# A change to a kernel

A Trainium2 kernel in Tile for eight cores. Each change is traced through the code before it is run; then its result is given, and at the end why.

## The inputs

From the reference program:

~~~python
D_MODEL = 1024
BATCH = 1
SEQ = 512
DEPTH = 1
A_HEADS = 8
A_HEAD_DIM = 64
A_WIDTH = A_HEADS * A_HEAD_DIM
MOBA_BLOCK = 256
MOBA_TOPK = 3
MOBA_QCHUNK = 32
ROPE_THETA = 10000.0
B_HEADS = 4
B_HEAD_DIM = 128
B_WIDTH = B_HEADS * B_HEAD_DIM
MLSTM_CHUNK = 64
CONV_WIDTH = 4
D_FF = ((8 * D_MODEL + 3 * 256 - 1) // (3 * 256)) * 256
NORM_EPS = 1e-6
IN_SIZES = [A_WIDTH, A_WIDTH, A_WIDTH,
            2 * B_WIDTH,
            B_WIDTH, B_WIDTH,
            B_HEADS, B_HEADS,
            D_MODEL, D_MODEL]
IN_WIDTH = sum(IN_SIZES)
IN_SPLITS = [int(s) for s in np.cumsum(IN_SIZES)[:-1]]
kernel_name = "moba_mlstm_gated_hybrid"
_drawn_inputs = setup_float32
def setup_float32(seed: int = 0) -> dict:
    key = jax.random.key(0)
    ks = jax.random.split(key, 16)
    nrm = jax.random.normal
    f32 = jnp.float32
    return {
        "x": nrm(ks[0], (BATCH, SEQ, D_MODEL), f32),
        "norm_mix_g": 1.0 + 0.02 * nrm(ks[1], (DEPTH, D_MODEL), f32),
        "w_in": nrm(ks[2], (DEPTH, D_MODEL, IN_WIDTH), f32) * D_MODEL ** -0.5,
        "conv_w": nrm(ks[3], (DEPTH, CONV_WIDTH, 2 * B_WIDTH), f32) * CONV_WIDTH ** -0.5,
        "b_igate": 0.1 * nrm(ks[4], (DEPTH, B_HEADS), f32),
        "b_fgate": jnp.linspace(3.0, 6.0, B_HEADS, dtype=f32)[None, :] + 0.1 * nrm(ks[5], (DEPTH, B_HEADS), f32),
        "mlstm_norm_g": 1.0 + 0.02 * nrm(ks[6], (DEPTH, B_WIDTH), f32),
        "w_proj_a": nrm(ks[7], (DEPTH, A_WIDTH, D_MODEL), f32) * A_WIDTH ** -0.5,
        "w_proj_b": nrm(ks[8], (DEPTH, B_WIDTH, D_MODEL), f32) * B_WIDTH ** -0.5,
        "w_out": nrm(ks[9], (DEPTH, D_MODEL, D_MODEL), f32) * D_MODEL ** -0.5,
        "norm_ffn_g": 1.0 + 0.02 * nrm(ks[10], (DEPTH, D_MODEL), f32),
        "w_gate_up": nrm(ks[11], (DEPTH, D_MODEL, 2 * D_FF), f32) * D_MODEL ** -0.5,
        "w_down": nrm(ks[12], (DEPTH, D_FF, D_MODEL), f32) * D_FF ** -0.5,
        "norm_final_g": 1.0 + 0.02 * nrm(ks[13], (D_MODEL,), f32),
    }
def setup_float32(seed=0):
    import zlib
    import numpy as np
    out = dict(_drawn_inputs(seed))
    spreads = {}
    factors = {'norm_mix_g': 4.548,
     'b_igate': 64.0,
     'mlstm_norm_g': 21.373,
     'norm_ffn_g': 4.1,
     'norm_final_g': 7.515}
    for name, (base, spread) in spreads.items():
        noise = np.random.default_rng([zlib.crc32(name.encode()), seed]).standard_normal(out[name].shape)
        drawn = base * np.exp(spread * noise) if base else spread * noise
        out[name] = __import__('jax').numpy.asarray(drawn.astype(out[name].dtype))
    for name, factor in factors.items():
        out[name] = (out[name] * factor).astype(out[name].dtype)
    return out
def setup_inputs():
    return {k: jnp.asarray(v).astype(jnp.bfloat16) for k, v in setup_float32(0).items()}
~~~

## The kernel

This version passes the check below. Lines that stand in the diff are not repeated here, as marked.

~~~python
import ml_dtypes
import numpy as np
import concourse.bass as bass
from concourse import mybir
F32 = mybir.dt.float32
BF = mybir.dt.bfloat16
ACT = mybir.ActivationFunctionType
ALU = mybir.AluOpType
AX = mybir.AxisListType
EPS = 1e-6
GROUPS = [list(range(8))]
def input_shard_spec():
    r8 = ("core_a", "core_b", "hbm")
    r4 = ("core_a", "core_b")
    return {
        "b_igate": (None, r4),
        "b_fgate": (None, r4),
        "mlstm_norm_g": (None, r8),
        "w_down": (None, r8, None),
    }
def _tables():
    r = np.arange(128)
    half = 32
    inv = 10000.0 ** (-np.arange(half, dtype=np.float64) / half)
# ... lines 25 to 42 stand in the diff
    V, S, G, PE = nc.vector, nc.scalar, nc.gpsimd, nc.tensor
    tab_bf, tab_f = _tables()
    cbf_d = nc.inline_tensor(tab_bf, name="tab_bf")
    cf_d = nc.inline_tensor(tab_f, name="tab_f")
    ENG = mybir.EngineType
    with tc.sbuf_pool(name="sb", bufs=1) as sb, tc.sbuf_pool(name="tmp", bufs=5) as tmp, \
            tc.psum_pool(name="ps", bufs=8) as pp, \
            tc.manual_schedule(engines={ENG.PE, ENG.DVE, ENG.Activation, ENG.Pool, ENG.SP}):
        def tf(name, shape=(128, 512)):
            return tmp.tile(list(shape), F32, name=name, tag="f")
        def tl(name, shape, dt=BF):
            return sb.tile(shape, dt, name=name)
        def ps(name, shape=(128, 512), dt=F32):
            return pp.tile(list(shape), dt, name=name, tag="p")
        Ya = tl("Ya", [64, 8, 64])
        Yb = tl("Yb", [64, 8, 66])
        Gt = tl("Gt", [128, 8, 2, 64])
# ... lines 60 to 83 stand in the diff
        w1 = tl("w1", [128, 8, 194])
        wqk = tl("wqk", [128, 8, 128])
        wqb = tl("wqb", [128, 8, 128])
# ... lines 87 to 115 stand in the diff
        wb = tl("wb", [128, 4, 1024])
        wo = tl("wo", [128, 8, 1024])
        Wa = ins["w_proj_a"][0].rearrange("(k p) c -> p k c", p=128)
# ... lines 119 to 124 stand in the diff
            for j in range(4):
                ld(xo[h * 64 + j * 16:h * 64 + (j + 1) * 16],
# ... lines 127 to 140 stand in the diff
        WG = ins["w_gate_up"][0].rearrange("(k p) c -> p k c", p=128)
        ld(wg[:], WG[:, :, bass.ds(pid * 352, 352)])
# ... lines 143 to 165 stand in the diff
            sems=13,
        ) as cc:
            s_ya, s_yb, s_g, s_ua, s_ub = cc.sems[:5]
            s_r, s_o = cc.sems[5:9], cc.sems[9:13]
            def a2a_rows(dst, src, sem):
                n = cc.remote_dma_broadcast_einops(dst, src, remote_sem=sem,
# ... lines 172 to 229 stand in the diff
            V.scalar_tensor_tensor(nab[:], xf[:], -1.0, xf[:], op0=ALU.mult, op1=ALU.min)
            ef = tl("ef", [128, 4], F32)
# ... lines 232 to 285 stand in the diff
            for j in range(4):
# ... lines 287 to 331 stand in the diff
                n = 512 - 128 * j
                mp = ps("mp")
                PE.matmul(mp[:, 0:n], kb[:, j * 128:(j + 1) * 128], qb[:, 128 * j:], start=True, stop=True)
# ... lines 335 to 340 stand in the diff
                          start=True, stop=True)
            fm = tl("fm", [128, 4], F32)
            V.tensor_tensor(fm[:], Mcp[:, 0:4], Fs[:], ALU.add)
            V.tensor_scalar(fm[:], fm[:], -85.0, None, op0=ALU.max)
            flo = tl("flo", [128, 4], F32)
            S.activation(flo[:], fm[:], ACT.Exp, scale=-1.0)
# ... lines 347 to 355 stand in the diff
                V.tensor_tensor(zg[:], z[:], rb[:], ALU.mult)
                tg = tf(f"tg{i}")
                S.activation(tg[:], zg[:], ACT.Tanh, scale=0.5)
# ... lines 359 to 389 stand in the diff
                    PE.transpose(t[:, f], src(f), idb[0:64, 0:64])
# ... lines 391 to 400 stand in the diff
                        cc_ = 4 * hf + c
# ... lines 402 to 414 stand in the diff
            G.tensor_tensor(rsb_[:], sqb[:], mhalf[0:64], ALU.pow)
            ybn = tl("ybn", [64, 4, 2, 64])
# ... lines 417 to 442 stand in the diff
                          start=True, stop=True)
            gf = tl("gf", [128, 8], F32)
            G.tensor_copy(gf[:], gf16[:])
            us = [tl(f"u2{h}", [128, 4, 64]) for h in range(2)]
            for h in range(2):
                V.tensor_tensor(us[h][:], up[:, :, h],
                                gf[:, 4 * h:4 * h + 4].unsqueeze(2).to_broadcast([128, 4, 64]), ALU.mult)
                s = (s_ua, s_ub)[h]
                n = cc.remote_dma_broadcast_einops(Uf[h][:], us[h][:].rearrange("c k t -> c (k t)"), remote_sem=s,
# ... lines 452 to 458 stand in the diff
                    for q in range(4):
                        nc.sync.dma_start(
                            out=h1r[h * 64 + q * 16:h * 64 + (q + 1) * 16, j],
                            in_=h1[h * 64 + j * 16:h * 64 + (j + 1) * 16, q * 128:(q + 1) * 128])
            sizes = [128, 128, 96]
            gu = []
            for c in range(3):
                for w in (wg, wu):
                    gu.append((w, c, ps("gu")))
            for h in range(2):
                for w, c, z in gu:
                    for k in range(4):
                        PE.matmul(z[0:sizes[c]], w[:, 4 * h + k, c * 128:c * 128 + sizes[c]],
                                  Uf[h][:, :, k * 64:(k + 1) * 64], start=(h == 0 and k == 0),
                                  stop=(h == 1 and k == 3))
            hT = []
            for c in range(3):
                n = sizes[c]
                sg = tf(f"sg{c}")
                S.activation(sg[0:n], gu[2 * c][2][0:n], ACT.Silu)
                a = tl(f"hT{c}", [128, 4, 8, 16])
                V.tensor_tensor(a[0:n].rearrange("c j s p -> c s j p"),
# ... lines 481 to 506 stand in the diff
                                                   remote_sem=s_o[j], repeat="R (q p) n -> S (R p) q n",
# ... lines 508 to 520 stand in the diff
~~~

## The check

Each version is built for the chip and then run in the instruction-level simulator with its race detector on. The run must end, and the outputs must be finite and agree with the reference within bounds. A version can fail by a data race, a semaphore race, a deadlock, NaN or inf, wrong values, a read of memory that it has not written, or a refusal by the build. The simulator fills memory that was never written with NaN and refuses most reads of bytes that still belong to an earlier tile. Tile gives a tile its slot at its first write; tiles of one tag take their slots in the order in which the code first writes them, while other ready work may be reordered; a deadlock over slots is found when the kernel is built.

## Change 1, to the kernel above

~~~diff
--- before.py
+++ after.py
@@ -25,18 +25,12 @@
     ang = np.arange(512, dtype=np.float64)[None, :] * inv[r % 32][:, None]
     cos = np.cos(ang)
     sin = np.sin(ang) * np.where((r % 64) < 32, 1.0, -1.0)[:, None]
-    ident = np.eye(128)
-    mask = np.where(r[None, :] > r[:, None], -1e30, 0.0)
-    sel = np.zeros((128, 4, 64))
-    m = np.arange(64)
-    for i in range(2):
-        sel[i * 64 + m, i, m] = 1.0
-        sel[i * 64 + (m + 32) % 64, 2 + i, m] = 1.0
-    bf = np.concatenate([ident, mask, sel.reshape(128, 256), cos, sin], axis=1)
-    tri = (r[:, None] <= r[None, :]).astype(np.float32)
+    swap = np.zeros((128, 128))
+    swap[(r // 64) * 64 + (r + 32) % 64, r] = 1.0
+    bf = np.concatenate([swap, cos, sin], axis=1)
     both = (r[:, None] % 64 == r[None, :] % 64).astype(np.float32)
     both16 = (r[:, None] % 16 == r[None, :] % 16).astype(np.float32)
-    f = np.concatenate([ident, tri, np.ones((128, 128)), both, both16], axis=1)
+    f = np.concatenate([both, both16], axis=1)
     return bf.astype(ml_dtypes.bfloat16), f.astype(np.float32)
 def kernel(tc, ins, outs):
     nc = tc.nc
@@ -60,24 +54,15 @@
         Uf = [tl("Ufa", [128, 8, 256]), tl("Ufb", [128, 8, 256])]
         Acc = [tl(f"Acc{j}", [128, 8, 128]) for j in range(4)]
         OutT = [tl(f"OutT{j}", [128, 1024]) for j in range(4)]
-        S.preload_act_table_set("natural_log_exp_and_others")
         x_sb = tl("x_sb", [128, 4, 1024])
         xv = ins["x"][0].rearrange("(j p) c -> p j c", p=128)
-        cbf = tl("cbf", [128, 1536])
-        cf = tl("cf", [128, 512], F32)
+        for q in range(4):
+            nc.scalar.dma_start(out=x_sb[:, :, q * 256:(q + 1) * 256], in_=xv[:, :, q * 256:(q + 1) * 256])
+        S.preload_act_table_set("natural_log_exp_and_others")
         gm16 = tl("gm16", [128, 8])
-        idb = tl("idb", [128, 128])
-        G.memset(idb[:], 1.0)
-        G.affine_select(out=idb[:], in_=idb[:], pattern=[[-1, 128]], compare_op=ALU.is_equal,
-                        fill=0.0, base=0, channel_multiplier=1)
-        for j in range(4):
-            nc.scalar.dma_start(out=x_sb[:, j], in_=xv[:, j])
-            if j == 0:
-                nc.scalar.dma_start(out=gm16[:], in_=ins["norm_mix_g"][0].rearrange("(k p) -> p k", p=128))
-        ident, mask = idb[:], cbf[:, 128:256]
-        sel = cbf[:, 256:512].rearrange("p (a m) -> p a m", a=4)
-        cosT, sinT = cbf[:, 512:1024], cbf[:, 1024:1536]
-        identf, trif, onesf, bothf = (cf[:, i * 128:(i + 1) * 128] for i in range(4))
+        def ld(dst, src):
+            nc.sync.dma_start(out=dst, in_=src)
+        ld(gm16[:], ins["norm_mix_g"][0].rearrange("(k p) -> p k", p=128))
         pid = nc.sync.partition_id()
         hd = pid // 2
         W = ins["w_in"][0].rearrange("(k p) c -> p k c", p=128)
@@ -87,29 +72,22 @@
         wkb = tl("wkb", [128, 8, 128])
         wga = tl("wga", [128, 8, 128])
         wgb = tl("wgb", [128, 8, 128])
-        def ld(dst, src):
-            nc.sync.dma_start(out=dst, in_=src)
-        ld(wqk[:, :, 0:64], W[:, :, bass.ds(pid * 64, 64)])
-        ld(wqk[:, :, 64:128], W[:, :, bass.ds(pid * 64 + 512, 64)])
-        ld(cf[:], cf_d[:, 0:512])
-        ld(w1[:, :, 192:193], W[:, :, bass.ds(hd + 3584, 1)])
-        ld(w1[:, :, 193:194], W[:, :, bass.ds(hd + 3588, 1)])
         ld(w1[:, :, 0:64], W[:, :, bass.ds(pid * 64 + 1024, 64)])
         ld(w1[:, :, 64:128], W[:, :, bass.ds(pid * 64 + 2560, 64)])
         ld(w1[:, :, 128:192], W[:, :, bass.ds(pid * 64 + 3072, 64)])
-        ld(cbf[:, 512:1536], cbf_d[:, 512:1536])
-        ld(cbf[:, 0:512], cbf_d[:, 0:512])
+        ld(w1[:, :, 192:193], W[:, :, bass.ds(hd + 3584, 1)])
+        ld(w1[:, :, 193:194], W[:, :, bass.ds(hd + 3588, 1)])
         ld(wqb[:], W[:, :, bass.ds(hd * 128 + 1536, 128)])
+        ld(wkb[:], W[:, :, bass.ds(hd * 128 + 2048, 128)])
         cw16 = tl("cw16", [128, 2, 4])
         CW = ins["conv_w"][0].rearrange("w c -> c w")
         ld(cw16[:, 0], CW[bass.ds(hd * 128, 128)])
         ld(cw16[:, 1], CW[bass.ds(hd * 128 + 512, 128)])
-        ld(wkb[:], W[:, :, bass.ds(hd * 128 + 2048, 128)])
-        bif16 = tl("bif16", [128, 2])
-        gml16 = tl("gml16", [128, 64])
-        nc.gpsimd.dma_start(out=bif16[:, 0:1], in_=ins["b_igate"][0].partition_broadcast(128))
-        nc.gpsimd.dma_start(out=bif16[:, 1:2], in_=ins["b_fgate"][0].partition_broadcast(128))
-        nc.gpsimd.dma_start(out=gml16[:], in_=ins["mlstm_norm_g"][0].partition_broadcast(128))
+        ld(wqk[:, :, 0:64], W[:, :, bass.ds(pid * 64, 64)])
+        ld(wqk[:, :, 64:128], W[:, :, bass.ds(pid * 64 + 512, 64)])
+        cbf = tl("cbf", [128, 1152])
+        ld(cbf[:], cbf_d[:])
+        swap, cosT, sinT = cbf[:, 0:128], cbf[:, 128:640], cbf[:, 640:1152]
         ld(wga[:], W[:, :, bass.ds(pid * 128 + 3592, 128)])
         ld(wgb[:], W[:, :, bass.ds(pid * 128 + 4616, 128)])
         wa = tl("wa", [128, 4, 1024])
@@ -119,6 +97,8 @@
         Wb = ins["w_proj_b"][0].rearrange("(k p) c -> p k c", p=128)
         Wo = ins["w_out"][0].rearrange("(k p) c -> p k c", p=128)
         for k in range(0, 4, 2):
+            ld(wb[:, k:k + 2], Wb[:, k:k + 2])
+        for k in range(0, 4, 2):
             ld(wa[:, k:k + 2], Wa[:, k:k + 2])
         xo = tl("xo", [128, 512])
         for h in range(2):
@@ -127,14 +107,6 @@
                    ins["x"][0][bass.ds(pid * 16 + j * 128, 16), h * 512:(h + 1) * 512])
         for k in range(0, 8, 2):
             ld(wo[:, k:k + 2], Wo[:, k:k + 2])
-        for k in range(0, 4, 2):
-            ld(wb[:, k:k + 2], Wb[:, k:k + 2])
-        gf16 = tl("gf16", [128, 8])
-        ld(gf16[:], ins["norm_ffn_g"][0].rearrange("(k p) -> p k", p=128))
-        gl16 = tl("gl16", [128, 128])
-        for q in range(8):
-            nc.sync.dma_start(out=gl16[q * 16:(q + 1) * 16],
-                              in_=ins["norm_final_g"][q * 128:(q + 1) * 128].partition_broadcast(16))
         wg = tl("wg", [128, 8, 352])
         wu = tl("wu", [128, 8, 352])
         wd = tl("wd", [128, 3, 1024])
@@ -143,23 +115,56 @@
         ld(wu[:], WG[:, :, bass.ds(pid * 352 + 2816, 352)])
         ld(wd[:, 0:2], ins["w_down"][0][0:256].rearrange("(k p) c -> p k c", p=128))
         ld(wd[0:96, 2], ins["w_down"][0][256:352])
+        idb = tl("idb", [128, 128])
+        G.memset(idb[:], 1.0)
+        G.affine_select(out=idb[:], in_=idb[:], pattern=[[-1, 128]], compare_op=ALU.is_equal,
+                        fill=0.0, base=0, channel_multiplier=1)
+        ident = idb[:]
+        wrm = tl("wrm", [128, 512])
+        V.memset(wrm[:], 0.0)
         zer = tl("zer", [128, 512], F32)
-        G.memset(zer[:], 0.0)
+        V.memset(zer[:], 0.0)
+        onesf = tl("onesf", [128, 128], F32)
+        V.memset(onesf[:], 1.0)
+        zps = [tl(f"zp{i}", [128, 515]) for i in range(2)]
+        for z in zps:
+            V.memset(z[:, 0:3], 0.0)
+        vab = tl("vab", [128, 4, 2, 65])
+        V.memset(vab[:], 1.0)
+        bif16 = tl("bif16", [128, 2])
+        gml16 = tl("gml16", [128, 64])
+        nc.gpsimd.dma_start(out=bif16[:, 0:1], in_=ins["b_igate"][0].partition_broadcast(128))
+        nc.gpsimd.dma_start(out=bif16[:, 1:2], in_=ins["b_fgate"][0].partition_broadcast(128))
+        nc.gpsimd.dma_start(out=gml16[:], in_=ins["mlstm_norm_g"][0].partition_broadcast(128))
+        epsc = tl("epsc", [128, 1], F32)
+        G.memset(epsc[:], EPS)
         mhalf = tl("mhalf", [128, 4], F32)
         G.memset(mhalf[:], -0.5)
-        epsc = tl("epsc", [128, 1], F32)
-        G.memset(epsc[:], EPS)
-        vab = tl("vab", [128, 4, 130])
-        G.memset(vab[:], 1.0)
-        zps = [tl(f"zp{i}", [128, 515]) for i in range(2)]
-        for z in zps:
-            G.memset(z[:, 0:3], 0.0)
+        identf = tl("identf", [128, 128], F32)
+        G.tensor_copy(identf[:], idb[:])
+        trif = tl("trif", [128, 128], F32)
+        G.memset(trif[:], 1.0)
+        G.affine_select(out=trif[:], in_=trif[:], pattern=[[1, 128]], compare_op=ALU.is_ge,
+                        fill=0.0, base=0, channel_multiplier=-1)
+        mask = tl("mask", [128, 128])
+        G.memset(mask[:], 0.0)
+        G.affine_select(out=mask[:], in_=mask[:], pattern=[[-1, 128]], compare_op=ALU.is_ge,
+                        fill=-1e30, base=0, channel_multiplier=1)
         bif = tl("bif", [128, 2], F32)
         G.tensor_copy(bif[:], bif16[:])
         gml = tl("gml", [128, 64], F32)
         G.tensor_scalar(gml[:], gml16[:], 0.5, None, op0=ALU.mult)
         gm = tl("gm", [128, 8], F32)
         V.tensor_copy(gm[:], gm16[:])
+        gf16 = tl("gf16", [128, 8])
+        gl16 = tl("gl16", [128, 128])
+        cf = tl("cf", [128, 256], F32)
+        bothf, cf16 = cf[:, 0:128], cf[:, 128:256]
+        G.dma_start(out=gf16[:], in_=ins["norm_ffn_g"][0].rearrange("(k p) -> p k", p=128))
+        G.dma_start(out=cf[:], in_=cf_d[:])
+        for q in range(8):
+            G.dma_start(out=gl16[q * 16:(q + 1) * 16],
+                        in_=ins["norm_final_g"][q * 128:(q + 1) * 128].partition_broadcast(16))
         with tc.collective(
             replica_groups=GROUPS,
             shared_outs=[Ya[:], Yb[:], Gt[:], Uf[0][:], Uf[1][:]] + [a[:] for a in Acc] + [o[:] for o in OutT],
@@ -172,58 +177,55 @@
                                                    rearrange="R (S p) j f -> S (j p) R f",
                                                    sizes=dict(S=8, p=16))
                 cc.wait_inc(sem, n, acquire=[dst])
+            wm = ps("wm")
+            for _ in range(6):
+                PE.matmul(wm[:], ident, wrm[:], start=True, stop=True)
             uT = tl("uT", [128, 8, 512])
-            ssq = tl("ssq", [128, 4], F32)
-            junk = tl("junk", [128, 1024])
-            for j in range(4):
-                tp = ps("tp", (128, 8, 128), BF)
-                for k in range(8):
-                    PE.transpose(tp[:, k], x_sb[:, j, k * 128:(k + 1) * 128], ident)
-                for q in range(2):
-                    V.tensor_tensor(
-                        uT[:, 4 * q:4 * q + 4, j * 128:(j + 1) * 128], tp[:, 4 * q:4 * q + 4],
-                        gm[:, 4 * q:4 * q + 4].unsqueeze(2).to_broadcast([128, 4, 128]), ALU.mult)
-                S.activation(junk[:], x_sb[:, j], ACT.Square, accum_out=ssq[:, j:j + 1])
+            ssq = tl("ssq", [128, 2, 4], F32)
+            junk = tl("junk", [128, 512])
+            for q in range(4):
+                tp = ps("tp", (128, 2, 512), BF)
+                for i in range(2):
+                    k = 2 * q + i
+                    for j in range(4):
+                        PE.transpose(tp[:, i, j * 128:(j + 1) * 128], x_sb[:, j, k * 128:(k + 1) * 128], ident)
+                    V.tensor_scalar(uT[:, k], tp[:, i], gm[:, k:k + 1], None, op0=ALU.mult)
+                if q % 2:
+                    for j in range(4):
+                        S.activation(junk[:], x_sb[:, j, (q // 2) * 512:(q // 2 + 1) * 512], ACT.Square,
+                                     accum_out=ssq[:, q // 2, j:j + 1])
+            sst = tl("sst", [128, 4], F32)
+            G.tensor_tensor(sst[:], ssq[:, 0], ssq[:, 1], ALU.add)
             lnx = tl("lnx", [128, 4], F32)
             rs = tl("rs", [128, 4], F32)
-            S.activation(lnx[:], ssq[:], ACT.Ln, scale=1.0 / 1024, bias=epsc[:])
+            S.activation(lnx[:], sst[:], ACT.Ln, scale=1.0 / 1024, bias=epsc[:])
             S.activation(rs[:], lnx[:], ACT.Exp, scale=-0.5)
+            rs8 = tl("rs8", [128, 4], F32)
+            G.tensor_scalar(rs8[:], rs[:], 0.125, None, op0=ALU.mult)
+            rsh = tl("rsh", [128, 4], F32)
+            G.tensor_scalar(rsh[:], rs[:], 0.5, None, op0=ALU.mult)
+            dg = tl("dg", [128, 8, 128])
+            G.tensor_tensor(dg[:], ident.unsqueeze(1).to_broadcast([128, 8, 128]),
+                            cw16[:].rearrange("p a b -> p (a b)").unsqueeze(2).to_broadcast([128, 8, 128]), ALU.mult)
             def proj(w):
                 z = ps("z")
                 for k in range(8):
                     PE.matmul(z[:], w[:, k], uT[:, k], start=(k == 0), stop=(k == 7))
                 return z
-            zqk = proj(wqk)
-            rbp = ps("rbp")
-            for j in range(4):
-                PE.matmul(rbp[:, j * 128:(j + 1) * 128], rs[:, j:j + 1].to_broadcast([128, 128]), identf,
-                          start=True, stop=True)
-            rb = tl("rb", [128, 512], F32)
-            S.copy(rb[:], rbp[:])
-            cosr = tl("cosr", [128, 512], F32)
-            sinr = tl("sinr", [128, 512], F32)
-            V.tensor_tensor(cosr[:], cosT, rbp[:], ALU.mult)
-            V.tensor_tensor(sinr[:], sinT, rbp[:], ALU.mult)
             zif = tl("zif", [128, 4, 2], F32)
-            ot = tl("ot", [128, 4, 64], F32)
-            ra = tl("ra", [128, 512])
-            rbb = tl("rbb", [128, 512])
             g1s = [ps("g1", (128, 2, 256)) for _ in range(2)]
             for j in range(4):
                 for k in range(8):
                     PE.matmul(g1s[j // 2][:, j % 2, 0:194], uT[:, k, j * 128:(j + 1) * 128], w1[:, k],
                               start=(k == 0), stop=(k == 7))
+            rbp = ps("rbp")
+            for j in range(4):
+                PE.matmul(rbp[:, j * 128:(j + 1) * 128], rs[:, j:j + 1].to_broadcast([128, 128]), identf[:],
+                          start=True, stop=True)
             for b in range(2):
                 rsb = rs[:, 2 * b:2 * b + 2].unsqueeze(2)
                 V.tensor_tensor(zif[:, 2 * b:2 * b + 2], g1s[b][:, :, 192:194],
                                 rsb.to_broadcast([128, 2, 2]), ALU.mult)
-                if b == 0:
-                    V.tensor_tensor(ra[:], zqk[:], cosr[:], ALU.mult)
-                    V.tensor_tensor(rbb[:], zqk[:], sinr[:], ALU.mult)
-            rps = [ps("rp"), ps("rp")]
-            for i in range(2):
-                PE.matmul(rps[i][0:64], sel[:, i], ra[:], start=True, stop=False)
-                PE.matmul(rps[i][0:64], sel[:, 2 + i], rbb[:], start=False, stop=True)
             xf = tl("xf", [128, 4], F32)
             V.tensor_scalar(xf[:], zif[:, :, 1], bif[:, 1:2], None, op0=ALU.add)
             nab = tl("nab", [128, 4], F32)
@@ -232,54 +234,38 @@
             S.activation(ef[:], nab[:], ACT.Exp)
             l1 = tl("l1", [128, 4], F32)
             S.activation(l1[:], ef[:], ACT.Ln, bias=1.0)
+            rb = tl("rb", [128, 512], F32)
+            S.copy(rb[:], rbp[:])
             S.preload_act_table_set("exp_and_others")
-            qT = tl("qT", [64, 512])
-            kT = tl("kT", [64, 512])
-            S.activation(qT[:], rps[0][0:64], ACT.Copy, scale=0.125)
-            for b in range(2):
-                rsb = rs[:, 2 * b:2 * b + 2].unsqueeze(2)
-                V.tensor_tensor(vab[:, 2 * b:2 * b + 2, 0:64], g1s[b][:, :, 0:64],
-                                rsb.to_broadcast([128, 2, 64]), ALU.mult)
+            def vevac(b):
+                rsb = rs[:, 2 * b:2 * b + 2].unsqueeze(2).unsqueeze(3)
+                V.tensor_tensor(vab[:, 2 * b:2 * b + 2, :, 0:64],
+                                g1s[b][:, :, 0:128].rearrange("p j (a d) -> p j a d", a=2),
+                                rsb.to_broadcast([128, 2, 2, 64]), ALU.mult)
+            vevac(0)
             lf = tl("lf", [128, 4], F32)
             V.scalar_tensor_tensor(lf[:], xf[:], 0.0, l1[:], op0=ALU.min, op1=ALU.subtract)
             inc = tl("inc", [128, 4], F32)
             V.tensor_tensor_scan(inc[:], onesf[:, 0:4], lf[:], 0.0, op0=ALU.mult, op1=ALU.add)
-            V.tensor_copy(kT[:], rps[1][0:64])
-            for b in range(2):
-                rsb = rs[:, 2 * b:2 * b + 2].unsqueeze(2)
-                V.tensor_tensor(vab[:, 2 * b:2 * b + 2, 65:129], g1s[b][:, :, 64:128],
-                                rsb.to_broadcast([128, 2, 64]), ALU.mult)
-                V.tensor_tensor(ot[:, 2 * b:2 * b + 2], g1s[b][:, :, 128:192],
-                                rsb.to_broadcast([128, 2, 64]), ALU.mult)
-            zqb = proj(wqb)
             Fp = ps("Fp")
-            PE.matmul(Fp[:, 0:4], trif, lf[:], start=True, stop=False)
-            PE.matmul(Fp[:, 1:4], onesf, inc[:, 0:3], start=False, stop=True)
+            PE.matmul(Fp[:, 0:4], trif[:], lf[:], start=True, stop=False)
+            PE.matmul(Fp[:, 1:4], onesf[:], inc[:, 0:3], start=False, stop=True)
             Fs = tl("Fs", [128, 4], F32)
             V.tensor_copy(Fs[:], Fp[:, 0:4])
             aa = tl("aa", [128, 4], F32)
             V.scalar_tensor_tensor(aa[:], zif[:, :, 0], bif[:, 0:1], Fs[:], op0=ALU.add, op1=ALU.subtract)
-            dg = tl("dg", [128, 8, 128])
-            V.tensor_tensor(dg[:], ident.unsqueeze(1).to_broadcast([128, 8, 128]),
-                            cw16[:].rearrange("p a b -> p (a b)").unsqueeze(2).to_broadcast([128, 8, 128]), ALU.mult)
+            vevac(1)
+            og = tl("og", [128, 4, 64], F32)
+            for j in range(4):
+                S.activation(og[:, j], g1s[j // 2][:, j % 2, 128:192], ACT.Tanh, scale=rsh[:, j:j + 1])
+            G.tensor_scalar(og[:], og[:], 1.0, None, op0=ALU.add)
+            G.tensor_tensor(og[:], og[:], gml[:].unsqueeze(1).to_broadcast([128, 4, 64]), ALU.mult)
+            zqb = proj(wqb)
             V.tensor_tensor(zps[0][:, 3:515], zqb[:], rb[:], ALU.mult)
-            nmx = tl("nmx", [128, 4], F32)
-            sps, Ps = [], []
-            for j in range(4):
-                n = (j + 1) * 128
-                sp = ps("sp")
-                PE.matmul(sp[:, 0:n], qT[:, j * 128:n], kT[:, 0:n], start=True, stop=False)
-                PE.matmul(sp[:, j * 128:n], ident, mask, start=False, stop=True)
-                V.reduce_max(nmx[:, j:j + 1], sp[:, 0:n], axis=AX.X, negate=True)
-                P = tl(f"P{j}", [128, n])
-                S.activation(P[:], sp[:, 0:n], ACT.Exp, bias=nmx[:, j:j + 1])
-                Ps.append(P)
-            zkb = proj(wkb)
             abp = ps("abp")
             for j in range(4):
-                PE.matmul(abp[:, j * 128:(j + 1) * 128], aa[:, j:j + 1].to_broadcast([128, 128]), identf,
+                PE.matmul(abp[:, j * 128:(j + 1) * 128], aa[:, j:j + 1].to_broadcast([128, 128]), identf[:],
                           start=True, stop=True)
-            V.tensor_tensor(zps[1][:, 3:515], zkb[:], rb[:], ALU.mult)
             Mb = tl("Mb", [128, 512], F32)
             V.tensor_tensor_scan(Mb[:], zer[:], abp[:], 0.0, op0=ALU.max, op1=ALU.max)
             Wm = []
@@ -287,45 +273,22 @@
                 w = tl(f"Wm{j}", [128, 512 - 128 * j], F32)
                 G.affine_select(out=w[:], in_=Mb[:, 128 * j:], pattern=[[1, 512 - 128 * j]],
                                 compare_op=ALU.is_ge, fill=1e30, base=0, channel_multiplier=-1)
+                S.activation(w[:], w[:], ACT.Exp, scale=-1.0, bias=aa[:, j:j + 1])
                 Wm.append(w)
+            zkb = proj(wkb)
+            V.tensor_tensor(zps[1][:, 3:515], zkb[:], rb[:], ALU.mult)
             def conv(i):
                 c = ps("cv")
                 for t in range(4):
                     PE.matmul(c[:], dg[:, 4 * i + t], zps[i][:, t:t + 512], start=(t == 0), stop=(t == 3))
                 th = tf(f"th{i}")
                 S.activation(th[:], c[:], ACT.Tanh, scale=0.5)
-                return c, th
-            def silu(i, c, th):
                 o = tl(f"qkb{i}", [128, 512])
                 V.scalar_tensor_tensor(o[:], th[:], 1.0, c[:], op0=ALU.add, op1=ALU.mult)
                 return o
-            c0 = conv(0)
-            PT = tl("PT", [128, 4, 512])
-            for j in range(4):
-                pt = ps("pt", (128, 4, 128), BF)
-                for s in range(j + 1):
-                    PE.transpose(pt[:, s], Ps[j][:, s * 128:(s + 1) * 128], ident)
-                V.tensor_copy(PT[:, 0:j + 1, j * 128:(j + 1) * 128], pt[:, 0:j + 1])
-            c1 = conv(1)
-            qb = silu(0, *c0)
-            kb = silu(1, *c1)
-            for j in range(4):
-                S.activation(Wm[j][:], Wm[j][:], ACT.Exp, scale=-1.0, bias=aa[:, j:j + 1])
-            og = tl("og", [128, 4, 64], F32)
-            S.activation(og[:], ot[:], ACT.Tanh, scale=0.5)
-            G.tensor_scalar(og[:], og[:], 1.0, None, op0=ALU.add)
-            G.tensor_tensor(og[:], og[:], gml[:].unsqueeze(1).to_broadcast([128, 4, 64]), ALU.mult)
-            zga = proj(wga)
-            yp = ps("yp", (128, 4, 128))
-            for j in range(4):
-                for s in range(j + 1):
-                    PE.matmul(yp[:, j, 0:65], PT[:, s, j * 128:(j + 1) * 128], vab[:, s, 0:65],
-                              start=(s == 0), stop=(s == j))
-            ry = tl("ry", [128, 4, 1], F32)
-            V.reciprocal(ry[:], yp[:, :, 64:65])
-            ya = tl("ya", [128, 4, 64])
-            V.tensor_tensor(ya[:], yp[:, :, 0:64], ry[:].to_broadcast([128, 4, 64]), ALU.mult)
-            a2a_rows(Ya[:], ya[:], s_ya)
+            qb = conv(0)
+            kb = conv(1)
+            zqk = proj(wqk)
             csc = 0.25 * 128 ** -0.5
             Pm = []
             for j in range(4):
@@ -335,6 +298,10 @@
                 p = tl(f"Pm{j}", [128, n])
                 V.scalar_tensor_tensor(p[:], mp[:, 0:n], csc, Wm[j][:], op0=ALU.mult, op1=ALU.mult)
                 Pm.append(p)
+            ra = tl("ra", [128, 512])
+            rbb = tl("rbb", [128, 512])
+            V.tensor_tensor(ra[:], zqk[:], cosT, ALU.mult)
+            V.tensor_tensor(rbb[:], zqk[:], sinT, ALU.mult)
             Mcp = ps("Mcp")
             for j in range(4):
                 PE.matmul(Mcp[:, j:j + 1], Mb[0:1, j * 128:(j + 1) * 128], onesf[0:1, 0:1],
@@ -347,9 +314,31 @@
             np_ = ps("np", (128, 4, 128))
             for j in range(4):
                 for s in range(j + 1):
-                    PE.matmul(np_[:, j, 0:65], Pm[s][:, (j - s) * 128:(j - s + 1) * 128], vab[:, s, 65:130],
+                    PE.matmul(np_[:, j, 0:65], Pm[s][:, (j - s) * 128:(j - s + 1) * 128], vab[:, s, 1],
                               start=(s == 0), stop=(s == j))
-            zgb = proj(wgb)
+            rp = ps("rp")
+            PE.matmul(rp[:], ident, ra[:], start=True, stop=False)
+            PE.matmul(rp[:], swap, rbb[:], start=False, stop=True)
+            den = tl("den", [128, 4, 1], F32)
+            V.tensor_tensor(den[:], np_[:, :, 64:65], flo[:].unsqueeze(2), ALU.max)
+            V.scalar_tensor_tensor(den[:], np_[:, :, 64:65], -1.0, den[:], op0=ALU.mult, op1=ALU.max)
+            rd = tl("rd", [128, 4, 1], F32)
+            V.reciprocal(rd[:], den[:])
+            hb = tl("hb", [128, 4, 64], F32)
+            V.tensor_tensor(hb[:], np_[:, :, 0:64], rd[:].to_broadcast([128, 4, 64]), ALU.mult)
+            qT = tl("qT", [64, 512])
+            kT = tl("kT", [64, 512])
+            S.copy(qT[:], rp[0:64])
+            V.tensor_tensor(kT[:], rp[64:128], rb[64:128], ALU.mult)
+            hss = tl("hss", [128, 4, 1], F32)
+            for j in range(4):
+                S.activation(junk[:, 0:64], hb[:, j], ACT.Square, scale=128 ** -0.5, accum_out=hss[:, j])
+            yb = tl("yb", [128, 4, 66])
+            V.tensor_tensor(yb[:, :, 0:64], hb[:], og[:], ALU.mult)
+            V.tensor_scalar(yb[:, :, 64:65], hss[:], EPS / 2, None, op0=ALU.add)
+            V.scalar_tensor_tensor(yb[:, :, 65:66], hss[:], EPS / 2, yb[:, :, 64:65], op0=ALU.add, op1=ALU.subtract)
+            a2a_rows(Yb[:], yb[:], s_yb)
+            zga = proj(wga)
             gt = tl("gt", [128, 8, 2, 64])
             def gate(i, z):
                 zg = tf(f"zg{i}")
@@ -359,31 +348,46 @@
                 G.tensor_scalar(gt[:, :, i].rearrange("c s (j p) -> c j s p", j=4),
                                 tg[:].rearrange("c (j s p) -> c j s p", j=4, s=8),
                                 0.5, 0.5, op0=ALU.mult, op1=ALU.add)
-            den = tl("den", [128, 4, 1], F32)
-            V.tensor_copy(den[:], np_[:, :, 64:65])
-            V.scalar_tensor_tensor(den[:], den[:], -1.0, den[:], op0=ALU.mult, op1=ALU.max)
-            V.tensor_tensor(den[:], den[:], flo[:].unsqueeze(2), ALU.max)
-            rd = tl("rd", [128, 4, 1], F32)
-            V.reciprocal(rd[:], den[:])
-            hb = tl("hb", [128, 4, 64], F32)
-            V.tensor_tensor(hb[:], np_[:, :, 0:64], rd[:].to_broadcast([128, 4, 64]), ALU.mult)
-            yb = tl("yb", [128, 4, 66])
-            hsq = tl("hsq", [128, 4, 64], F32)
-            V.tensor_tensor(hsq[:], hb[:], hb[:], ALU.mult)
-            hss = tl("hss", [128, 4], F32)
-            V.reduce_sum(hss[:], hsq[:], axis=AX.X)
-            V.tensor_scalar(hss[:], hss[:], 1.0 / 128, EPS / 2, op0=ALU.mult, op1=ALU.add)
-            V.tensor_copy(yb[:, :, 64:65], hss[:].unsqueeze(2))
-            V.tensor_tensor(yb[:, :, 65:66], hss[:].unsqueeze(2), yb[:, :, 64:65], ALU.subtract)
-            V.tensor_tensor(yb[:, :, 0:64], hb[:], og[:], ALU.mult)
-            a2a_rows(Yb[:], yb[:], s_yb)
+            nmx = tl("nmx", [128, 4], F32)
+            sps, Ps = [], []
+            for j in range(4):
+                n = (j + 1) * 128
+                sp = ps("sp")
+                PE.matmul(sp[:, 0:n], qT[:, j * 128:n], kT[:, 0:n], start=True, stop=False)
+                PE.matmul(sp[:, j * 128:n], ident, mask[:], start=False, stop=True)
+                V.reduce_max(nmx[:, j:j + 1], sp[:, 0:n], axis=AX.X, negate=True)
+                sps.append(sp)
+                if j % 2:
+                    V.tensor_tensor(nmx[:, j - 1:j + 1], nmx[:, j - 1:j + 1], rs8[:, j - 1:j + 1], ALU.mult)
+                    for i in (j - 1, j):
+                        n = (i + 1) * 128
+                        P = tl(f"P{i}", [128, n])
+                        S.activation(P[:], sps[i][:, 0:n], ACT.Exp, scale=rs8[:, i:i + 1], bias=nmx[:, i:i + 1])
+                        Ps.append(P)
             gate(0, zga)
+            zgb = proj(wgb)
+            PT = tl("PT", [128, 4, 512])
+            for j in range(4):
+                pt = ps("pt", (128, 4, 128), BF)
+                for s in range(j + 1):
+                    PE.transpose(pt[:, s], Ps[j][:, s * 128:(s + 1) * 128], ident)
+                V.tensor_copy(PT[:, 0:j + 1, j * 128:(j + 1) * 128], pt[:, 0:j + 1])
+            yp = ps("yp", (128, 4, 128))
+            for j in range(4):
+                for s in range(j + 1):
+                    PE.matmul(yp[:, j, 0:65], PT[:, s, j * 128:(j + 1) * 128], vab[:, s, 0],
+                              start=(s == 0), stop=(s == j))
+            ry = tl("ry", [128, 4, 1], F32)
+            V.reciprocal(ry[:], yp[:, :, 64:65])
+            ya = tl("ya", [128, 4, 64])
+            V.tensor_tensor(ya[:], yp[:, :, 0:64], ry[:].to_broadcast([128, 4, 64]), ALU.mult)
+            a2a_rows(Ya[:], ya[:], s_ya)
             gate(1, zgb)
             i_g = cc.remote_dma_broadcast_einops(Gt[:].rearrange("c r a f -> c r (a f)"),
                                                  gt[:].rearrange("c r a f -> c r (a f)"), remote_sem=s_g,
                                                  rearrange="R c S f -> S c R f")
             cc.wait_inc(s_g, i_g, acquire=[Gt[:]])
-            S.preload_act_table_set("silu_and_others")
+            S.preload_act_table_set("abs_reciprocal_sqrt_and_small")
             def tr64(src, name):
                 t = ps("t64", (128, 4, 64), BF)
                 for f in range(4):
@@ -391,10 +395,8 @@
                 d = tl(name, [128, 4, 64])
                 S.copy(d[:], t[:])
                 return d
-            hp = ps("hp")
-            PE.matmul(hp[:], ident, xo[:], start=True, stop=False)
-            def mproj(w, yT, i, stop):
-                m = tl(f"m{i}", [128, 8, 64])
+            def mz(w, yT):
+                zs = []
                 for hf in range(2):
                     z = ps("mz", (128, 4, 64))
                     for c in range(4):
@@ -402,13 +404,8 @@
                         for k in range(4):
                             PE.matmul(z[:, c], w[:, k, cc_ * 128:(cc_ + 1) * 128], yT[:, k],
                                       start=(k == 0), stop=(k == 3))
-                    V.tensor_tensor(m[:, 4 * hf:4 * hf + 4], z[:], Gt[:, 4 * hf:4 * hf + 4, i], ALU.mult)
-                for k in range(8):
-                    for h in range(2):
-                        PE.matmul(hp[h * 64:(h + 1) * 64], m[:, k], wo[:, k, h * 512:(h + 1) * 512],
-                                  start=False, stop=(stop and k == 7))
-            yaT = tr64(lambda f: Ya[:, 2 * f:2 * f + 2].rearrange("t r d -> t (r d)"), "yaT")
-            mproj(wa, yaT, 0, False)
+                    zs.append(z)
+                return zs
             sqb = tl("sqb", [64, 4], F32)
             V.reduce_sum(sqb[:], Yb[:, :, 64:66].rearrange("t (h e) o -> t h e o", e=2), axis=AX.XY)
             rsb_ = tl("rsb", [64, 4], F32)
@@ -417,26 +414,37 @@
             for h in range(4):
                 V.tensor_scalar(ybn[:, h], Yb[:, 2 * h:2 * h + 2, 0:64], rsb_[:, h:h + 1], None, op0=ALU.mult)
             ybT = tr64(lambda f: ybn[:, f].rearrange("t e d -> t (e d)"), "ybT")
-            mproj(wb, ybT, 1, True)
-            def rstd(src, tag, n):
-                sq = tl("sq" + tag, [128, 1], F32)
-                jk = tl("jk" + tag, [128, n])
-                S.activation(jk[:], src, ACT.Square, accum_out=sq[:])
-                return sq
-            def rstd2(sq, tag, comb):
-                p = ps("hs")
-                PE.matmul(p[:, 0:1], comb, sq[:], start=True, stop=True)
-                m = tl("m" + tag, [128, 1], F32)
-                V.tensor_scalar(m[:], p[:, 0:1], 1.0 / 1024, EPS, op0=ALU.mult, op1=ALU.add)
-                r = tl("r" + tag, [128, 1], F32)
-                G.tensor_tensor(r[:], m[:], mhalf[:, 0:1], ALU.pow)
-                return r
-            sq1 = rstd(hp[:], "1", 512)
+            zb2 = mz(wb, ybT)
+            yaT = tr64(lambda f: Ya[:, 2 * f:2 * f + 2].rearrange("t r d -> t (r d)"), "yaT")
+            za2 = mz(wa, yaT)
+            hps = [ps("hp", (128, 256)) for _ in range(2)]
+            for b in range(2):
+                PE.matmul(hps[b][:], ident, xo[:, b * 256:(b + 1) * 256], start=True, stop=False)
+            ma = tl("ma", [128, 8, 64])
+            mb = tl("mb", [128, 8, 64])
+            for m, z, i in ((mb, zb2, 1), (ma, za2, 0)):
+                for hf in range(2):
+                    V.tensor_tensor(m[:, 4 * hf:4 * hf + 4], z[hf][:], Gt[:, 4 * hf:4 * hf + 4, i], ALU.mult)
+                    if i == 0:
+                        V.tensor_tensor(m[:, 4 * hf:4 * hf + 4], m[:, 4 * hf:4 * hf + 4],
+                                        mb[:, 4 * hf:4 * hf + 4], ALU.add)
             h1b = tl("h1b", [128, 512])
-            V.tensor_copy(h1b[:], hp[:])
-            r1 = rstd2(sq1, "1", bothf)
+            sq1 = tl("sq1", [128, 2], F32)
+            for b in range(2):
+                for k in range(8):
+                    for h in range(2):
+                        PE.matmul(hps[b][h * 64:(h + 1) * 64], ma[:, k],
+                                  wo[:, k, h * 512 + b * 256:h * 512 + (b + 1) * 256],
+                                  start=False, stop=(k == 7))
+                S.activation(junk[:, 0:256], hps[b][:], ACT.Square, accum_out=sq1[:, b:b + 1])
+                V.tensor_copy(h1b[:, b * 256:(b + 1) * 256], hps[b][:])
+            hs = ps("hs")
+            for b in range(2):
+                PE.matmul(hs[:, 0:1], bothf, sq1[:, b:b + 1], start=(b == 0), stop=(b == 1))
+            r1 = tl("r1", [128, 1], F32)
+            S.activation(r1[:], hs[:, 0:1], ACT.Abs_reciprocal_sqrt, scale=1.0 / 1024, bias=epsc[:])
             dg1 = tl("dg1", [128, 128])
-            V.tensor_scalar(dg1[:], ident, r1[:], None, op0=ALU.mult)
+            S.activation(dg1[:], ident, ACT.Copy, scale=r1[:])
             up = ps("up", (128, 4, 2, 64))
             for c in range(4):
                 PE.matmul(up[:, c].rearrange("p h t -> p (h t)"), h1b[:, c * 128:(c + 1) * 128], dg1[:],
@@ -452,7 +460,9 @@
                                                    repeat="R c f -> S c R f")
                 cc.wait_inc(s, n, acquire=[Uf[h][:]])
             h1 = tl("h1", [128, 512], F32)
-            S.copy(h1[:], hp[:])
+            for b in range(2):
+                S.copy(h1[:, b * 256:(b + 1) * 256], hps[b][:])
+            S.preload_act_table_set("silu_and_others")
             h1r = tl("h1r", [128, 4, 128], F32)
             for h in range(2):
                 for j in range(4):
@@ -481,26 +491,35 @@
                                 gu[2 * c + 1][2][0:n].rearrange("c (s j p) -> c s j p", s=8, j=4),
                                 sg[0:n].rearrange("c (s j p) -> c s j p", s=8, j=4), ALU.mult)
                 hT.append(a)
-            def down(j):
-                part = tl(f"part{j}", [128, 8, 128])
+            S.preload_act_table_set("abs_reciprocal_sqrt_and_small")
+            dz = {}
+            def down(j, cs):
                 for h in range(2):
-                    z = ps("dz")
-                    for c in range(3):
+                    if (j, h) not in dz:
+                        dz[j, h] = ps("dz")
+                    z = dz[j, h]
+                    for c in cs:
                         n = sizes[c]
                         PE.matmul(z[:], hT[c][0:n, j].rearrange("c s p -> c (s p)"),
                                   wd[0:n, c, h * 512:(h + 1) * 512], start=(c == 0), stop=(c == 2))
+            def send_part(j):
+                part = tl(f"part{j}", [128, 8, 128])
+                for h in range(2):
                     (S.copy if h == 0 else V.tensor_copy)(
-                        part[:, 4 * h:4 * h + 4].rearrange("p q n -> p (q n)"), z[:])
+                        part[:, 4 * h:4 * h + 4].rearrange("p q n -> p (q n)"), dz[j, h][:])
                 a2a_rows(Acc[j][:], part[:], s_r[j])
-            def fin1(j):
+            def fin(j):
                 fp = ps("fp", (128, 128))
                 for r in range(8):
                     PE.matmul(fp[:], ident, Acc[j][:, r], start=(r == 0), stop=(r == 7))
                 h2 = tl(f"h2{j}", [128, 128], F32)
                 V.tensor_tensor(h2[:], fp[:], h1r[:, j], ALU.add)
-                return h2, rstd(h2[:], f"2{j}", 128)
-            def fin2(j, h2, sq):
-                r2 = rstd2(sq, f"2{j}", cf16[:])
+                sq = tl(f"sq2{j}", [128, 1], F32)
+                S.activation(junk[:, 0:128], h2[:], ACT.Square, accum_out=sq[:])
+                p = ps("hs")
+                PE.matmul(p[:, 0:1], cf16, sq[:], start=True, stop=True)
+                r2 = tl(f"r2{j}", [128, 1], F32)
+                S.activation(r2[:], p[:, 0:1], ACT.Abs_reciprocal_sqrt, scale=1.0 / 1024, bias=epsc[:])
                 ob = tl(f"ob{j}", [128, 128])
                 V.scalar_tensor_tensor(ob[:], h2[:], r2[:], gl16[:], op0=ALU.mult, op1=ALU.mult)
                 n = cc.remote_dma_broadcast_einops(OutT[j][:].rearrange("p (q n) -> p q n", q=8), ob[:],
@@ -508,13 +527,14 @@
                                                    sizes=dict(q=8))
                 cc.wait_inc(s_o[j], n, acquire=[OutT[j][:]])
                 nc.sync.dma_start(out=outs[0][0, j * 128:(j + 1) * 128], in_=OutT[j][:])
-            cf16 = tl("cf16", [128, 128], F32)
-            nc.sync.dma_start(out=cf16[:], in_=cf_d[:, 512:640])
-            down(0)
-            down(1)
-            down(2)
-            f0 = fin1(0)
-            down(3)
-            fin2(0, *f0)
-            for j in range(1, 4):
-                fin2(j, *fin1(j))
+            down(0, (0, 1))
+            down(1, (0, 1))
+            down(0, (2,))
+            send_part(0)
+            down(1, (2,))
+            send_part(1)
+            for j in (2, 3):
+                down(j, (0, 1, 2))
+                send_part(j)
+            for j in range(4):
+                fin(j)
~~~

### Trace

1. Hunks in order.
 - Tables: `bf` becomes `[swap, cos, sin]`, 1152 wide; `f` becomes `[both, both16]`, 256 wide.
 - Loads: `x_sb` by column quarters; queue order changed; `cbf` and `cf` resized; `gf16`, `gl16`, `cf` move to the GpSimd queue.
 - Constants built on chip: `onesf`, `identf`, `trif`, `mask`, `wrm`; `vab` is `[128,4,2,65]`.
 - Front: warm-up tile `wm`; `tp` is `(128,2,512)` bf16; `ssq` is `[128,2,4]`; `rs8`, `rsh`, `dg` on GpSimd.
 - Middle: the mLSTM branch and `s_yb` come before attention and `s_ya`; rope runs on unscaled `zqk`; q's scale moves into the Exp.
 - Tail: two `hps` banks, `ma`/`mb` merged before `wo`, `Abs_reciprocal_sqrt`, `down` split by `cs`, one `fin`.

2. Tables. 128 + 512 + 512 = 1152 matches `ld(cbf[:], cbf_d[:])` and the slices 0:128, 128:640, 640:1152. `cf` is 256 wide, with `bothf` at 0:128 and `cf16` at 128:256. Is any old name left with a stale shape? `sel` has no reader. `trif`, `identf` and `mask` are now tiles and every matmul uses `[:]`; `onesf` is always indexed. `cf16` is already an access pattern and is passed bare. Closed.

3. Generated masks. `trif` keeps 1 where i − p ≥ 0, so tri[p,i] = 1 for p ≤ i, as `r[:, None] <= r[None, :]` gave. `mask` keeps 0 where p − i ≥ 0 and fills −1e30 for i > p, the old condition. `identf` copies `idb` after its `affine_select`. These are GpSimd instructions on tracked SBUF tiles, so Tile supplies the waits that the Trainium skill's GPSIMD page asks for between Pool instructions.

4. Front loop, q = 0: `tp[:, 0]` gets four transposes of k = 0, then V scales it into `uT[:, 0]`; then `tp[:, 1]` gets k = 1. PE writes the bank that V is reading. Is that a collision? The tile is 2·512·2 = 2048 bytes, one bank, and Tile serializes two engines on one bank of a tensor. q = 1: Square over columns 0:512 goes into `ssq[:, 0, j]`. q = 3: columns 512:1024 go into `ssq[:, 1, j]`. x quarters 0 and 1 cover the first half. All eight `ssq` entries are written before `sst` adds them.

5. PSUM tag "p", eight slots. First writes: `wm`, four `tp`, two `g1`, `rbp` fill eight. `Fp` needs a ninth: `wm` has no reader and ends with its six matmuls, and `tp` ends at the V scale, so slots return without later PE work. `g1` stays until `og`, which needs `rsh`, ACT order and the `vevac` reads of `g1` before it. Then `zqb`, `abp`, `zkb`, two `cv`, four `mp`, each drained by a V or ACT line that needs nothing from a later tile, and `zqk`, whose V lines stand behind those of the four `mp`. `np_` and `rp` overlap. At `sp`, the scores wait for their pair's `nmx`, beside `zga`: with all four scores, five live.

6. Does ACT or V order close a cycle there? `gate(0, zga)` sits after the `sp` loop on V and ACT, and the loop needs only `qT`, `kT`, `mask`. `zgb` waits for gate(1), while `pt` and `yp` use other slots. No cycle.

7. Value layout. `vevac(b)` maps g1 columns 0:64 to `vab[..., 0, 0:64]` and 64:128 to `vab[..., 1, 0:64]`; column 64 keeps the memset 1.0. `yp` reads `vab[:, s, 0]`, `np_` reads `vab[:, s, 1]`, 65 columns each. `og` reads 128:192 with `scale=rsh`, that is 0.5·rs per token, equal to the old `ot` followed by scale 0.5.

8. Rope. `swap[(r//64)*64+(r+32)%64, r]`: r = 0 takes row 32, r = 40 takes row 8, r = 64 takes row 96. Output 0 is x0·cos + x32·sin[32], with sin negated for rows ≥ 32: the rotation's sign. `cosT` repeats with r % 32, so the k half is covered. `kT` reads PSUM partitions 64:128 and `rb[64:128]` and writes 0:64. Legal? Only one input is in PSUM, and the vector page's hang needs two SBUF tensor inputs in different quadrants; here there is one. Starts 64 and 0 are quadrant starts.

9. Softmax scale. k is scaled by `rb`, q is not. `nmx` is −max(sp), multiplied by `rs8` = rs/8; the Exp is exp(rs8·sp − rs8·max). For j = 1 the pair is 0, 1; for j = 3 it is 2, 3; `rs8[:, i]` matches query tile i. rs is positive, so the maximum is preserved; masked entries go to 0. No infinity arises.

10. mLSTM. `Wm[j]` becomes an Exp right after its `affine_select`; the fill 1e30 gives 0. `den` = max(np, flo), then max(−np, that): the same |np| bound. Square with scale 128^−0.5 accumulates hb²/128 in F32 `hss`, then EPS/2 is added; column 64 holds the bf16 part and column 65 the remainder, as before. `rd` stays finite because `flo` is positive.

11. ACT sets. Ln and Exp of the norm and `l1` precede `exp_and_others`; Tanh and Exp follow it. `abs_reciprocal_sqrt_and_small` is loaded after both gates' Tanh, `silu_and_others` after `r1` and `dg1`, and the first again after the three Silu. No special function crosses a switch. Is Square in the exp set? The ScalarE page lists its contents only in part, but says a back end pass loads a table before an activation that needs one.

12. Output projection. Live slots: `zb2` 2, `za2` 2, `hps` 2, with the `t64` tiles drained by `S.copy`. That is at most eight. Each `hps[b]` is its own bank, opened by the ident matmul over all 128 partitions; later ones have start=False. For b = 0, h = 1 the columns are 512:768; for b = 1, h = 1, 768:1024. `mb` is written in full before `ma` adds it, and gate indices 1 and 0 match `wb` and `wa`. `hs` sums both columns of `sq1` through `bothf`: all 1024 features.

13. Tail slots. Six `gu` tiles beside two `hps` make eight, and `hps` is freed by the `h1` copies, which need no gate-up result. `down(0,(0,1))` and `down(1,(0,1))` open four `dz`, using hT0 and hT1, while two `gu` may remain: six. `start` is only c = 0 and `stop` only c = 2, each tile its own bank, so the split groups do not clear each other. Then `send_part` copies after c = 2. `fin` needs `Acc[j]`, all sent before `fin(0)`.

14. Semaphores. `s_yb`, `s_ya`, `s_g` are each used once with their own `wait_inc`; the order changed identically on every core and each send precedes its wait. `s_r[j]` and `s_o[j]` stay one per j. No shared count appears.

15. Operand check. GpSimd's `sst`, `rs8`, `rsh`, `dg` and `og` instructions touch SBUF only. New V instructions have at most one PSUM tensor input. Space: 1.25 KiB of tables, `ot`, `cosr`, `sinr`, `hsq` and the halved `junk` leave, while a few KiB arrive; no limit is near.

16. Weighing. No fault followed from any step. The riskiest access is the `kT` line crossing partitions 64 to 0, closed by its single SBUF input and quadrant starts; next, the `Abs_reciprocal_sqrt` name and table set, whose acceptance no printed line proves. The forecast is that the version passes.

Verdict before the run: it passes the check (chance of passing: 80 in 100).

### Result

The version passed the check.

## Why change 1 passed

A near version was refused by the build:

~~~text
AssertionError: scalar_tensor_tensor: in0 and in1 cannot both be in PSUM; an instruction reads at most one non-scalar input from PSUM (copy one to SBUF first)
~~~

From that version to this one:

~~~diff
--- before.py
+++ after.py
@@ -321,6 +321,6 @@
             PE.matmul(rp[:], swap, rbb[:], start=False, stop=True)
             den = tl("den", [128, 4, 1], F32)
-            V.scalar_tensor_tensor(den[:], np_[:, :, 64:65], -1.0, np_[:, :, 64:65], op0=ALU.mult, op1=ALU.max)
-            V.tensor_tensor(den[:], den[:], flo[:].unsqueeze(2), ALU.max)
+            V.tensor_tensor(den[:], np_[:, :, 64:65], flo[:].unsqueeze(2), ALU.max)
+            V.scalar_tensor_tensor(den[:], np_[:, :, 64:65], -1.0, den[:], op0=ALU.mult, op1=ALU.max)
             rd = tl("rd", [128, 4, 1], F32)
             V.reciprocal(rd[:], den[:])
~~~

The easiest place to break was the denominator of the mLSTM branch, where two bounds on the matmul result `np_[:, :, 64:65]` are both taken while that tile sits in PSUM. The rule comes from the message, and the PSUM skill page agrees: a VectorE instruction may take at most one tensor input from PSUM, and given two, the chip reads the second as zeros without an error.

The near version took |np| in one instruction, with `np_[:, :, 64:65]` as both in0 and in1, and the builder refused it.

The passing lines split the inputs. `V.tensor_tensor(den[:], np_[:, :, 64:65], flo[:].unsqueeze(2), ALU.max)` reads one PSUM tensor and the SBUF tile `flo`. Then `op0=ALU.mult, op1=ALU.max` takes −np from PSUM and `den` from SBUF. The result is max(−np, max(np, flo)), the same value as max(|np|, flo), and still positive. The old kernel met the rule by first copying: `V.tensor_copy(den[:], np_[:, :, 64:65])`.

The merged gate product obeys it too: `z[hf][:]` is multiplied by the SBUF tile `Gt`, and `ma` and `mb` are added as SBUF tiles.

The trace in hindsight. The forecast was right. Step 15 closed the deciding rule ("at most one PSUM tensor input") and step 10 the equal value, though step 15 did not name the `den` lines and step 16 ranked `kT` as riskiest.

Step 6 is false in "the loop needs only `qT`, `kT`, `mask`": the pair's `nmx` multiply and the Exp also read `rs8`, as step 9 says; `rs8` is written long before. Step 15 is loose in "1.25 KiB of tables": per partition `cbf` loses 768 bytes, `cf` 1024, and the old separate `cf16` tile 512, together 2.25 KiB.

The result settles that `Abs_reciprocal_sqrt` and its set name are accepted, and that slots and space sufficed. Step 5's slot order was partly judged without a full count.

To carry over. When a VectorE instruction on a matmul result is fused or shortened, count its tensor inputs in PSUM, the same tile given twice included; at most one is allowed.
